# A change to a kernel

A Trainium2 kernel in raw Bass. Each change is traced through the code before it is run; then its result is given, and at the end why.

## The inputs

From the reference program:

~~~python
D_MODEL = 1024
BATCH = 1
SEQ = 512
DEPTH = 2
N_MIXERS = 2
N_POOL_GROUPS = 4
POOL_GROUP = D_MODEL // N_POOL_GROUPS
POOL_WINDOWS = (2, 4, 8, 16)
N_HEADS = 16
QK_NOPE = 64
QK_ROPE = 32
V_HEAD = 64
Q_LORA = D_MODEL // 4
KV_LORA = D_MODEL // 8
ROPE_THETA = 10000.0
D_FF = 11 * D_MODEL // 4
Q_BLOCK = 128
EPS = 1e-6
N_MOD = 9
N_POOL_LAYERS = (DEPTH + 1) // 2
N_MLA_LAYERS = DEPTH // 2
ATTN_SCALE = (QK_NOPE + QK_ROPE) ** -0.5
HEAD_DIM = 64
SB_HEADS = 8
SB_WIDTH = SB_HEADS * HEAD_DIM
NSA_HEADS = 8
NSA_KV_HEADS = 2
NSA_GROUP = NSA_HEADS // NSA_KV_HEADS
NSA_WIDTH = NSA_HEADS * HEAD_DIM
NSA_KV_WIDTH = NSA_KV_HEADS * HEAD_DIM
NSA_BRANCHES = 3
CMP_LEN = 32
CMP_STRIDE = 16
CMP_HIDDEN = 256
SEL_BLOCK = 64
SEL_TOP_N = 8
WINDOW = 512
NORM_EPS = 1e-6
FORCED_BONUS = 1e4
NEG_INF = -1e30
N_IN = 4 * SB_WIDTH + NSA_WIDTH + 6 * NSA_KV_WIDTH + NSA_BRANCHES * NSA_HEADS + NSA_WIDTH + 2 * D_MODEL
_drawn_inputs = setup_inputs
def setup_inputs(seed=0):
    out = dict(first_inputs(seed))
    for name, value in second_inputs(seed + 1).items():
        if name != "x":
            out[name + "_2"] = value
    return out
def setup_inputs(seed=0):
    import zlib
    import numpy as np
    out = dict(_drawn_inputs(seed))
    spreads = {}
    factors = {'pool_b': 3.956,
     'mla_q_norm': 6.183,
     'norm_g_2': 8.0,
     'q_norm_g_2': 8.0,
     'k_norm_g_2': 8.0,
     'cmp_pe_2': 8.0,
     'cmp_b1_2': 8.0}
    for name, (base, spread) in spreads.items():
        noise = np.random.default_rng([zlib.crc32(name.encode()), seed]).standard_normal(out[name].shape)
        drawn = base * np.exp(spread * noise) if base else spread * noise
        out[name] = __import__('jax').numpy.asarray(drawn.astype(out[name].dtype))
    for name, factor in factors.items():
        out[name] = (out[name] * factor).astype(out[name].dtype)
    return out
~~~

## The kernel

This version passes the check below. Parts that the changes do not touch are left out, as marked.

~~~python
from contextlib import ExitStack
import numpy as np
import concourse.bass as bass
from concourse import mybir
ALU = mybir.AluOpType
ACT = mybir.ActivationFunctionType
AXX = mybir.AxisListType.X
F32 = mybir.dt.float32
F32R = mybir.dt.float32r
I32 = mybir.dt.int32
P = 128
D = 1024
S = 512
# ... lines 14 to 17 left out
RAW, RING, LEAD = 2, 4, 2
# ... lines 19 to 22 left out
ATTN_SCALE = 96 ** -0.5
# ... lines 24 to 30 left out
        self.sem, self.values, self.planned, self.given = sem, {}, 0, 0
# ... lines 32 to 39 left out
    def at(self, label):
        return self.values[label]
    def give(self, instruction, label):
        self.given += 1
        assert self.values[label] == self.given, (label, self.values[label], self.given)
        instruction.then_inc(self.sem, 1)
# ... lines 46 to 50 left out
        self.tile, self.sem, self.count, self.free = tile, sem, 0, None
# ... lines 52 to 54 left out
class Chain:
    def __init__(self, engine, sem):
        self.engine, self.sem, self.n = engine, sem, 0
    def link(self, instruction):
        instruction.then_inc(self.sem, 1)
        self.n += 1
    def sync(self):
        self.engine.wait_ge(self.sem, self.n)
    def step(self, instruction):
        self.link(instruction)
        self.sync()
class Columns:
    def __init__(self):
        self.at, self.n = {}, 0
    def add(self, name, n):
        self.at[name] = self.n
# ... lines 71 to 81 left out
def kernel_program(nc, stream, ada, xT, params, consts, constsr, pool_band, mla_rope, rope_cst,
                   pos, w2, held, out, NU):
    col = param_columns()
    with ExitStack() as ctx:
        top = [(nc.sbuf_base + 63) // 64 * 64]
        def at(name, shape, dt=F32):
            size = 4 * int(np.prod(shape[1:]))
            made = nc.alloc_sbuf_tensor_at(name, shape, dt, offset=top[0])
            top[0] += (size + 31) // 32 * 32
            return made
# ... lines 92 to 101 left out
        std = at("std", [P, S])
        rstd_base = top[0]
        rstd = at("rstd", [P, S])
        ta_base = top[0]
        ta = at("ta", [P, 2, S])
        tb = at("tb", [P, 2, S])
# ... lines 108 to 148 left out
        square_tiles = [sq[:, 0], sq[:, 1], std[:], rstd[:], ta[:, 0], ta[:, 1], tb[:, 0], tb[:, 1]]
# ... lines 150 to 182 left out
        psum = ctx.enter_context(nc.psum_tensor("psum", [P, 8, S], F32))
        def sem(name):
            return ctx.enter_context(nc.semaphore(name))
# ... lines 186 to 196 left out
        hi_ready, lo_ready, lo_begun = sem("hi_ready"), sem("lo_ready"), sem("lo_begun")
# ... lines 198 to 201 left out
        prod = Signal(sem("products"))
        evac = Signal(sem("evacuated"))
        evac_hi = Signal(sem("evacuated_hi"))
        sq_ready = Signal(sem("squares"))
        sums = Signal(sem("sums"))
# ... lines 207 to 216 left out
        scaled = Signal(sem("scaled"))
        part_hi = Signal(sem("part_hi"))
        h_ready = Signal(sem("h_ready"))
        value = Signal(sem("values"))
        full = Signal(sem("h_in_full"))
        combined = Signal(sem("combined"))
        combined_hi = Signal(sem("combined_hi"))
        combined_lo = Signal(sem("combined_lo"))
        summed = Signal(sem("weights_summed"))
        added = sem("weights_added")
# ... lines 227 to 233 stand in the diff
        def bank(g):
            return psum[:, g % 4]
        class Cursor:
            u, g, d, r, added = 0, 4, 0, 0, 0
        cur = Cursor()
        source, home, negated = {}, {}, set()
        def plan_loads(first, end):
            for u in range(first, end):
                slot = raw_slots[cur.r % RAW]
                home[u] = (slot, slot.free, cur.d)
                source[u] = (slot.tile, slot.sem, slot.plan())
                slot.free = (lo_ready, u + 1)
# ... lines 246 to 261 left out
        FFNS = ("ffn0", "ffn1", "ffn2", "ffn3")
        def plan_pre(L):
            if L in FULL:
                if L == "ffn0":
                    sq_ready.plan(*[(L, "pre", c) for c in range(NC)])
                    x_squares.plan((L, "pre"))
                    sums.plan((L, "pre", NC - 1))
                else:
                    for c in (NC - 2, NC - 1):
                        x_squares.plan((L, "pre", c))
                        sums.plan((L, "pre", c))
# ... lines 273 to 278 left out
        def plan_post(L):
# ... lines 280 to 284 left out
            sums.plan((F, "y"), (F, "xy"), (F, "z"))
# ... lines 286 to 291 left out
        def plan_ffn(L):
# ... lines 293 to 306 left out
            if L == "ffn0":
                plan_loads(u, u + 2)
                for v, slot in ((u + 2, pair_slots[2]), (u + 3, pair_slots[0])):
                    home[v] = (slot, None, cur.d)
                    source[v] = (slot.tile, slot.sem, slot.plan())
                    slot.free = (lo_ready, v + 1)
# ... lines 313 to 317 left out
            for j in range(PAIRS):
# ... lines 319 to 330 left out
                plan_pair_load(L, j, "a21", z, d + 2, None, (lo_ready, u + 5))
                plan_pair_load(L, j, "a22", b, d + 3, None, (lo_ready, u + 6))
                plan_pair_load(L, j, "last", w, d + 3, u + 6, (lo_ready, u + 7))
# ... lines 334 to 372 left out
        def split_hi(act, u):
            if u >= own["units"]:
                return
            tile, ready, count = source[u]
            act.wait_ge(ready, count)
            if u >= RING:
                act.wait_ge(prod.sem, prod.at(("u", u - RING)))
            act.activation(w_hi[:, u % RING], tile, ACT.Copy,
                           scale=-1.0 if u in negated else 1.0).then_inc(hi_ready, 1)
        def split_lo(dve, u, early=False):
            if not early and (own["by_gpsimd"] <= u < own["ffn3", "u"] + LEAD or u >= own["by_gpsimd_2"] - LEAD):
                return
            if u == own["ffn3", "u"] + LEAD:
                dve.wait_ge(lo_ready, u)
            dve.wait_ge(hi_ready, u + 1)
            low = w_hi[:, u % RING].bitcast(F32)
            if u in negated:
                op = dve.scalar_tensor_tensor(out=w_lo[:, u % RING], in0=source[u][0], scalar=-1.0, in1=low,
                                              op0=ALU.mult, op1=ALU.subtract)
            else:
                op = dve.tensor_tensor(w_lo[:, u % RING], source[u][0], low, ALU.subtract)
            op.then_inc(lo_ready, 1)
        def low_gpsimd(pool, u):
            pool.wait_ge(hi_ready, u + 1)
            pool.tensor_tensor(w_lo[:, u % RING], source[u][0], w_hi[:, u % RING].bitcast(F32),
                               ALU.subtract).then_inc(lo_ready, 1)
        def lows_gpsimd(pool, first, end):
            pool.wait_ge(lo_ready, first)
            for u in range(first, end):
                low_gpsimd(pool, u)
# ... lines 403 to 407 left out
        def three_passes(pe, dst, weights, moving, first=True, last=True, skip=False):
# ... lines 409 to 423 left out
        def dense_first(pe, L, u, g, units, lag=0):
            first = range(units if lag == 0 else 3)
            pe.wait_ge(part_hi.sem, part_hi.at((L, 0)))
            for m in first:
                pe.wait_ge(lo_ready, u + m + 1)
# ... lines 429 to 435 left out
            for k in range(1, NC + lag):
                if k < NC:
                    pe.wait_ge(h_ready.sem, h_ready.at((L, k)))
                for m in range(units):
# ... lines 440 to 442 left out
                    if c == 0:
                        pe.wait_ge(lo_ready, u + m + 1)
# ... lines 445 to 449 left out
        def dense(pe, u, g):
            pe.wait_ge(lo_ready, u + 1)
# ... lines 452 to 462 left out
        def column_sums(pe, squares, b, place, first=False):
# ... lines 464 to 479 left out
        def first_squares_act(act):
            for c in range(NC):
                if c % 2 == 0:
                    act.wait_ge(x_loaded[c // 2], 16)
                sq_ready.give(act.activation(square_tiles[c], X[:, c], ACT.Square, scale=1.0 / 32), ("ffn0", "pre", c))
# ... lines 485 to 488 left out
            act.activation(silu_row[:, 0:S], psum[:, 0], ACT.Copy)
            act.activation(silu_row[:, S:D], psum[:, 1], ACT.Copy).then_inc(row_ready, 1)
            full_root_act(act, "ffn0")
        def first_squares_dve(dve, order):
            total = square_tiles[0]
            dve.wait_ge(sq_ready.sem, sq_ready.at(("ffn0", "pre", 0)))
            for c in range(1, NC):
                dve.wait_ge(sq_ready.sem, sq_ready.at(("ffn0", "pre", c)))
                op = dve.tensor_tensor(total, total, square_tiles[c], ALU.add)
                if c < NC - 1:
                    order.step(op)
                else:
                    x_squares.give(op, ("ffn0", "pre"))
        def full_root_act(act, L):
            act.wait_ge(sums.sem, sums.at((L, "pre", NC - 1)))
            roots.give(act.activation(stat[:, 3], sum_columns(4, 0), ACT.Sqrt, bias=eps[:, 0:1]), (L, "pre"))
        def full_pe(pe, L):
            pe.wait_ge(x_squares.sem, x_squares.at((L, "pre")))
            sums.give(column_sums(pe, square_tiles[0], 4, 0, first=True), (L, "pre", NC - 1))
        def gathered_pe(pe, L):
            for part, c in enumerate((NC - 2, NC - 1)):
                pe.wait_ge(x_squares.sem, x_squares.at((L, "pre", c)))
                sums.give(column_sums(pe, sq[:, part], 4, 0, first=(part == 0)), (L, "pre", c))
        def gather_dve(dve, order, L, c):
# ... lines 513 to 515 left out
            if c == 0:
                order.link(square(sq[:, 0]))
            elif c < NC - 1:
                order.step(square(sq[:, 1]))
                added = dve.tensor_tensor(sq[:, 0], sq[:, 0], sq[:, 1], ALU.add)
                if c < NC - 2:
                    order.step(added)
# ... lines 523 to 534 left out
        def pre_act(act, L, shift=None, between=None):
            for c in range(NC):
                act.wait_ge(scaled.sem, scaled.at((L, c)))
                if shift is None:
                    op = act.activation(h_hi[:, c], tb[:, c % 2], ACT.Copy)
                else:
                    op = act.activation(h_hi[:, c], tb[:, c % 2], ACT.Identity, bias=mod[:, shift, c:c + 1])
                part_hi.give(op, (L, c))
                if L in FFNS:
                    full.give(act.activation(h_full[:, c], tb[:, c % 2], ACT.Identity, bias=mod[:, shift, c:c + 1]),
# ... lines 545 to 551 left out
        def negate_act(act, L, c):
            act.wait_ge(full.sem, full.at((L, c)))
            act.activation(t_sum[:, T3, c // 2], h_full[:, c, HALF:S], ACT.Copy, scale=-1.0).then_inc(parts_negated, 1)
        def scale_dve(dve, L, c, columns):
# ... lines 556 to 559 left out
            scaled.give(dve.scalar_tensor_tensor(out=tb[:, c % 2], in0=X[:, c], scalar=columns[:, c:c + 1],
                                                 in1=psum[:, 5], op0=ALU.mult, op1=ALU.mult), (L, c))
        def low_dve(dve, L, c, shift):
            dve.wait_ge(part_hi.sem, part_hi.at((L, c)))
            if shift is None:
                op = dve.tensor_tensor(h_lo[:, c], tb[:, c % 2], h_hi[:, c].bitcast(F32), ALU.subtract)
            else:
                op = dve.scalar_tensor_tensor(out=h_lo[:, c], in0=tb[:, c % 2], scalar=mod[:, shift, c:c + 1],
                                              in1=h_hi[:, c].bitcast(F32), op0=ALU.add, op1=ALU.subtract)
            h_ready.give(op, (L, c))
        def column_dve(dve, own_order, to, gains, index, weight=1.0):
            dve.wait_ge(mod_biased, index - 1)
            own_order.step(dve.scalar_tensor_tensor(out=to[:], in0=mod[:, index], scalar=1.0, in1=gains,
                                                    op0=ALU.add, op1=ALU.mult))
            if weight != 1.0:
                own_order.step(dve.tensor_scalar(to[:], to[:], weight, None, ALU.mult))
        def pre_dve(dve, L, columns, shift=None):
# ... lines 577 to 582 left out
        def post_chunk_act(act, L, n, g, y, scale=1.0 / 32, bias=0.0):
            F = (L, "post")
            units_ahead = n == NC - 1 and ahead(L) is not None
            if units_ahead:
                split_hi(act, ahead(L))
# ... lines 588 to 596 left out
            to_y, to_z = ((std[:], tb[:, 0]) if n == 0 else (ta[:, 0], ta[:, 1]) if n == NC - 1
                          else (tile[:, 0], tile[:, 1]))
            act.activation(to_y, bank(g + n), ACT.Square, scale=scale, bias=bias).then_inc(sq_ready.sem, 1)
            if units_ahead:
                split_hi(act, ahead(L) + 1)
            act.activation(to_z, y(n), ACT.Square, scale=1.0 / 32).then_inc(sq_ready.sem, 1)
            if n == NC - 1:
                sq_ready.give_loop(F, 2 * NC)
        def post_chunk_dve(dve, own_order, L, n, g, y):
# ... lines 606 to 608 left out
            if units_ahead and L != "mla":
                split_lo(dve, ahead(L), early=True)
# ... lines 611 to 673 left out
        def post_act(act, L):
            F = (L, "post")
            act.wait_ge(sums.sem, sums.at((F, "y")))
# ... lines 677 to 679 left out
        def post_dve(dve, own_order, L, y, after, columns, shift):
# ... lines 681 to 684 left out
            dve.wait_ge(sums.sem, sums.at((F, "z")))
# ... lines 686 to 848 left out
        def pair_pe(pe, L, j):
            u = own[L, j]
            of_a, of_b, of_c = pair_banks(j)
            def product(r, b, moving, first):
                pe.wait_ge(lo_ready, u + r + 1)
# ... lines 854 to 884 left out
        def first_chunks_pe(pe, L, u0, g0):
            late = {2: (0, 1), 3: (2,), 4: (3,), 5: (4,), 6: (5,), 7: (6, 7)}
            def chunk(m, c):
                if c == 0:
                    pe.wait_ge(lo_ready, u0 + m + 1)
# ... lines 890 to 905 left out
        def ffn_pe(pe, L):
# ... lines 907 to 922 left out
            for k in range(24):
                n, m = divmod(k, 3)
                ks = range(8 * m, min(8 * m + 8, NF))
                pe.wait_ge(lo_ready, u1 + k + 1)
# ... lines 927 to 1000 left out
        def ffn_act(act, L, shift):
# ... lines 1002 to 1017 left out
            for q in range(2):
                combine_hi_act(act, L, (T2, T3)[q])
                if q == 0:
                    act.activation(t_sum[:, T4], t_sum[:, T2], ACT.Copy).then_inc(t2_copied, 1)
# ... lines 1022 to 1110 left out
        def combine_t4_dve(dve, L):
            dve.wait_ge(t2_copied, FFNS.index(L) + 1)
            combined.give(dve.tensor_tensor(t_sum[:, T4], t_sum[:, T4], h_full[:, 1:NC:2, 0:HALF], ALU.subtract), (L, T4))
        def combine_lo_dve(dve, L, x):
            dve.wait_ge(combined_hi.sem, combined_hi.at((L, x)))
            if x == T2:
                dve.wait_ge(t2_copied, FFNS.index(L) + 1)
# ... lines 1118 to 1216 left out
        def pool_pe(pe, L):
            u, g = own[L, "u"], own[L, "g"]
            for group in range(4):
                pair, half = divmod(group, 2)
                s = (u + pair) % RING
                pe.wait_ge(lo_ready, u + pair + 1)
# ... lines 1223 to 1276 left out
        def pool_dve(dve, own_order, L):
            b, scale = col.at["pool_b"], col.at["pool_scale"]
# ... lines 1279 to 1362 left out
        def softmax_act(act, L, A, extra):
            last = 4 * A["tasks"]
            def hi(k):
# ... lines 1366 to 1371 left out
                turned_hi.give(act.activation(
                    A["place"](0, t, rows, n, i),
                    psum[0:rows, 6 + k % 2, 0:n * P].rearrange("p (a n) -> p a n", n=P), ACT.Copy), (L, k))
# ... lines 1375 to 1391 left out
        def softmax_dve(dve, order, L, A, extra):
# ... lines 1393 to 1402 left out
            def scale(k):
# ... lines 1404 to 1407 left out
                order.step(dve.reciprocal(r, small[:, 2, k % 4:k % 4 + 1]))
# ... lines 1409 to 1423 left out
            for k in range(last):
                maximum(k + 1)
                scale(k)
# ... lines 1427 to 1439 left out
        def evac_split_act(act, g, hi, factor=1.0):
            act.wait_ge(prod.sem, prod.at(("g", g)))
            evac_hi.give(act.activation(hi, bank(g), ACT.Copy, scale=factor), g)
# ... lines 1443 to 1455 left out
        qr_hi = at("qr_hi", [P, 4, S], F32R)
        qr_lo = at("qr_lo", [P, 4, S], F32R)
# ... lines 1458 to 1463 left out
        lat = at("lat", [P, 4, S])
        mrope = at("mrope", [P, 2, S])
# ... lines 1466 to 1473 left out
        def plan_mla(L):
# ... lines 1475 to 1485 left out
            for n in ("nq", "nkv"):
                for signal in (sums, roots, inverses, spread):
                    signal.plan((L, n))
            part_hi.plan((L, "zeros"))
            for c in range(2):
                scaled.plan((L, "cq", c))
                part_hi.plan((L, "cq", c))
                h_ready.plan((L, "cq", c))
# ... lines 1494 to 1496 left out
            sums.plan((L, "rot", "k"))
# ... lines 1498 to 1507 left out
            for c in range(4):
                for signal in (sums, scaled, part_hi, h_ready):
# ... lines 1510 to 1583 left out
        def mla_extra(L):
            def product(pe, kind, p):
                g, u = own[L, "events"][kind, p], own[L, "unit_of"](kind, p)
                free_bank(pe, g)
                pe.wait_ge(lo_ready, u + 1)
# ... lines 1589 to 1604 left out
            def high(act, kind, p):
# ... lines 1606 to 1608 left out
                if kind == "v":
# ... lines 1610 to 1612 left out
                    evac_hi.give(act.activation(vt_hi[:, p % 2, :, 0:3:2, :], values_view(g), ACT.Copy), g)
                elif kind == "pv":
                    evac_split_act(act, g, on_hi[:, p])
                else:
                    act.wait_ge(prod.sem, prod.at(("g", g)))
                    for side, (rows, slot, hi, _) in enumerate(heads(kind, p)):
                        op = act.activation(hi[rows, slot], bank(g)[rows], ACT.Copy,
                                            scale=ATTN_SCALE if kind == "q" else 1.0)
                    evac_hi.give(op, g)
            def low(dve, kind, p):
# ... lines 1623 to 1630 left out
                else:
                    for rows, slot, hi, lo in heads(kind, p):
                        op = dve.scalar_tensor_tensor(out=lo[rows, slot], in0=bank(g)[rows],
                                                      scalar=ATTN_SCALE if kind == "q" else 1.0,
# ... lines 1635 to 1637 left out
            def run(eng, who, k, phase=0):
# ... lines 1639 to 1644 left out
                else:
                    t, i = divmod(k, 4)
                    p, at_ = t // 2, (t % 2, i)
                    if who == "act" and phase == 1 and k == 4 * 12 + 1:
                        split_hi(eng, own[L, "wo"])
# ... lines 1650 to 1669 left out
        def rope_sp(sp, L):
            for p in range(HEADS // 2):
                sp.wait_ge(h_ready.sem, h_ready.at((L, "rot", p // 2)))
                if p >= 2:
                    sp.wait_ge(scores.sem, scores.at((L, 4 * (2 * p - 3) + 3)))
                for t in (2 * p, 2 * p + 1):
                    src, to = ROPE_ROWS[t % 4]
                    for a, b in ((qt_hi, qr_hi), (qt_lo, qr_lo)):
                        sp.dma_start(a[to:to + 32, t % 4].bitcast(F32), b[src:src + 32, t // 4].bitcast(F32)).then_inc(rope_moved[p % 2], 16)
        ROTARY_BANKS = (7, 4)
        def rotary(r):
            return ta[:, r] if r < 2 else turned_q[:, r - 2]
        def mla_pe(pe, L):
            u, g = own[L, "u"], own[L, "g"]
            dense_first(pe, L, u, g, 4)
            for c in range(3):
                pe.wait_ge(sq_ready.sem, sq_ready.at((L, "n", c)))
                mm = column_sums(pe, (sq[:, 0], sq[:, 1], ta[:, 0])[c], (4, 4, 7)[c], 0, first=(c != 1))
                if c:
                    sums.give(mm, (L, ("nq", "nkv")[c - 1]))
            spread_pe(pe, (L, "nq"), 2, 6)
            spread_pe(pe, (L, "nkv"), 5, 5)
            pe.wait_ge(stage_loaded, own[L, "loaded"])
            pe.wait_ge(evac.sem, evac.at(("g", g + 3)))
            sums.give(pe.matmul(psum[:, 4], mconst[:], lat[:, 3], start=True, stop=True), (L, "rot", "k"))
            u, g = u + 4, g + 4
            pe.wait_ge(h_ready.sem, h_ready.at((L, "cq", 1)))
            pe.wait_ge(lo_ready, u + 1)
            for c in range(4):
                free_bank(pe, g + c)
                mm = three_passes(pe, bank(g + c), unit_blocks(u, (2 * c, 2 * c + 1)),
                                  chunks_of(cq_hi, cq_lo, (0, 1)))
# ... lines 1702 to 1708 stand in the diff
                          (L, "rot", r))
                if r == 1:
                    first_products(pe, "pe", -1)
            pe.wait_ge(scaled.sem, scaled.at((L, "rot", 3)))
            softmax_pe(pe, L, mla_attention, mla_extra(L))
            u, g = own[L, "wo"], own[L, "wog"]
            pe.wait_ge(evac.sem, evac.at(("g", own[L, "events"]["pv", 6])))
            for n in range(NC):
                pe.wait_ge(lo_ready, u + n + 1)
                free_bank(pe, g + n)
# ... lines 1719 to 1731 left out
        def split_value_act(act, label, src, hi, factor=1.0):
            act.wait_ge(scaled.sem, scaled.at(label))
            part_hi.give(act.activation(hi, src, ACT.Copy, scale=factor), label)
        def split_value_dve(dve, label, src, hi, lo):
            dve.wait_ge(part_hi.sem, part_hi.at(label))
            h_ready.give(dve.tensor_tensor(lo, src, hi.bitcast(F32), ALU.subtract), label)
        def mla_act(act, order, L):
            u, g = own[L, "u"], own[L, "g"]
            def zeros(c):
                tile = (qt_hi, qt_lo, kt_hi, kt_lo)[c // 2]
                rows, first = ((slice(96, 128), 0), (slice(0, 32), 1))[c % 2]
                act.activation(tile[rows, first:4:2], ones[rows, 0:1].unsqueeze(2).broadcast_to((32, 2, S)), ACT.Copy, scale=0.0)
            pre_act(act, L, 12, between=zeros)
            for tile in (vt_hi, vt_lo):
                op = act.activation(tile[:, :, :, 1, :].rearrange("p a b n -> p (a b) n"),
                                    ones[:, 0:1].unsqueeze(2).broadcast_to((P, 8, 64)), ACT.Copy, scale=0.0)
            part_hi.give(op, (L, "zeros"))
            act.dma_start(mrope[:], mla_rope).then_inc(stage_loaded, 16)
            act.dma_start(mconst[:], consts[:, PERM32 * P:(PERM32 + 1) * P]).then_inc(stage_loaded, 16)
            for c in range(3):
                act.wait_ge(evac.sem, evac.at(("g", g + c)))
                sq_ready.give(act.activation((sq[:, 0], sq[:, 1], ta[:, 0])[c], lat[:, c], ACT.Square,
                                             scale=1.0 / 16 if c < 2 else P ** -0.5), (L, "n", c))
            split_hi(act, u + 4)
            for n, b, row in (("nq", 4, 1), ("nkv", 7, 3)):
                act.wait_ge(sums.sem, sums.at((L, n)))
                roots.give(act.activation(stat[:, row], sum_columns(b, 0), ACT.Sqrt, bias=eps[:, 0:1]), (L, n))
# ... lines 1759 to 1775 stand in the diff
            out_act(act, L, u, g, y_mla_block)
        def out_act(act, L, u, g, y):
            preload(act, ACT.Sqrt)
            for n in range(NC):
                split_hi(act, u + n + LEAD)
                post_chunk_act(act, L, n, g, y)
            post_act(act, L)
        def rotate_dve(dve, order, label, src, cos, sin, swapped, dst):
            order.step(dve.tensor_tensor(dst, src, cos, ALU.mult))
            dve.wait_ge(sums.sem, sums.at(label))
            order.step(dve.tensor_tensor(std[:, :dst.shape[1]], swapped, sin, ALU.mult))
            scaled.give(dve.tensor_tensor(dst, dst, std[:, :dst.shape[1]], ALU.add), label)
        def mla_dve(dve, order, L):
            u, g = own[L, "u"], own[L, "g"]
            for k in range(3):
                dve.wait_ge(prod.sem, prod.at(("g", g + k)))
                evac.give(dve.tensor_copy(lat[:, k], bank(g + k)), ("g", g + k))
# ... lines 1793 to 1796 left out
            dve.wait_ge(prod.sem, prod.at(("g", g + 3)))
            evac.give(dve.tensor_copy(lat[:, 3], bank(g + 3)), ("g", g + 3))
            dve.wait_ge(spread.sem, spread.at((L, "nq")))
            for c in range(2):
                scaled.give(dve.scalar_tensor_tensor(out=ta[:, c], in0=lat[:, c], scalar=par[:, qn + c:qn + c + 1],
                                                     in1=psum[:, 6], op0=ALU.mult, op1=ALU.mult), (L, "cq", c))
            dve.wait_ge(spread.sem, spread.at((L, "nkv")))
            scaled.give(dve.scalar_tensor_tensor(out=tb[:, 0], in0=lat[:, 2], scalar=par[:, kn:kn + 1],
                                                 in1=psum[:, 5], op0=ALU.mult, op1=ALU.mult), (L, "kv"))
            for c in range(2):
                split_value_dve(dve, (L, "cq", c), ta[:, c], cq_hi[:, c], cq_lo[:, c])
# ... lines 1808 to 1842 stand in the diff
            split_lo(dve, u + 1)
            out_dve(dve, order, L, u, g, y_mla_block)
            follow(dve, order, L, y_mla_block)
        def out_dve(dve, order, L, u, g, y):
            post_columns(dve, order, L)
            for n in range(NC):
                split_lo(dve, u + n + LEAD)
                post_chunk_dve(dve, order, L, n, g, y)
        TAB = S + 32
        top[0] = region
        ya_hi = at("ya_hi", [P, 4, S], F32R)
# ... lines 1854 to 1968 left out
        def merged_a(n):
            return ma_first[:, n] if n < 4 else (ma_tail[:], std[:], zb[:, 0], zb[:, 1])[n - 4]
# ... lines 1971 to 1977 left out
        def plan_hybrid(l):
# ... lines 1979 to 2053 left out
            for n in range(ITEMS):
                sq_ready.plan((L, "n", n))
                sums.plan((L, "rot", n))
# ... lines 2057 to 2059 left out
            sums.plan((L, "n", 6), (L, "rot", 6))
# ... lines 2061 to 2125 left out
        def natural_pe(pe, u, g, per_unit, width, units_of, between=None):
            for m in range(units_of):
                if m and between is not None:
                    between(m)
                pe.wait_ge(lo_ready, u + m + 1)
# ... lines 2131 to 2217 left out
        def sb_act(act, order, L):
            def exps(m):
                if m < 16:
# ... lines 2221 to 2223 left out
                    for src, to in sb_spans(L, m):
                        order.link(act.activation(sb_t[:, to], src, ACT.Abs))
# ... lines 2226 to 2315 left out
                    pe.wait_ge(h_ready.sem, h_ready.at((L, "rot", 6)))
# ... lines 2317 to 2360 left out
        def merge_pe(pe, L, k):
            for x in range(MERGE_STEP * k, MERGE_STEP * (k + 1)):
# ... lines 2363 to 2365 left out
                if n == 0:
                    pe.wait_ge(lo_ready, u + 1)
# ... lines 2368 to 2393 left out
        def merge_low_dve(dve, u, part):
# ... lines 2395 to 2403 left out
            else:
                op.then_inc(lo_ready, 1)
        def merge_dve(dve, L, k):
# ... lines 2407 to 2413 left out
            for f in range(len(MERGE)):
                if f == 0 or MERGE[f - 1][2] != MERGE[f][2]:
                    part = k - 1 - MERGE_FIRST[f] // MERGE_STEP
                    if part in (0, 1):
                        if f == 0 and part == 0:
                            dve.wait_ge(lo_ready, own[L, "uf"] + LEAD)
# ... lines 2420 to 2486 left out
        def item_act(act, l, n):
            L, g = ("hy", l), own[("hy", l), "gb"] + B_Q + n
            act.wait_ge(prod.sem, prod.at(("g", g)))
            if n >= 2:
                act.wait_ge(sums.sem, sums.at((L, "rot", n - 2)))
# ... lines 2492 to 2505 left out
        def item_sine_dve(dve, order, L, n):
            dve.wait_ge(sums.sem, sums.at((L, "rot", n)))
# ... lines 2508 to 2510 left out
        def roots_act(act, L):
            act.wait_ge(sums.sem, sums.at((L, "rot", ITEMS - 1)))
# ... lines 2513 to 2525 left out
                pe.wait_ge(scaled.sem, scaled.at((L, "rot", n - 2)))
# ... lines 2527 to 2532 left out
                dve.wait_ge(h_ready.sem, h_ready.at((L, "rot", n - 2)))
                order.sync()
            dve.wait_ge(spread.sem, spread.at((L, "n", n)))
            scaled.give(dve.tensor_tensor(item_scaled(n), item(n)[1], psum[:, 6 + n % 2], ALU.mult), (L, "rot", n))
# ... lines 2537 to 2539 left out
            act.wait_ge(scaled.sem, scaled.at((L, "rot", n)))
# ... lines 2541 to 2548 left out
            dve.wait_ge(part_hi.sem, part_hi.at((L, "rot", n)))
# ... lines 2550 to 2571 left out
        def key_root_act(act, L):
            act.wait_ge(sums.sem, sums.at((L, "n", 6)))
# ... lines 2574 to 2588 left out
        def key_rotate_dve(dve, order, L):
# ... lines 2590 to 2592 left out
            dve.wait_ge(sums.sem, sums.at((L, "rot", 6)))
            order.step(dve.tensor_tensor(scratch, psum[:, 6, 0:32], rsin[:, S:S + 32], ALU.mult))
            scaled.give(dve.tensor_tensor(dst, dst, scratch, ALU.add), (L, "rot", 6))
        def key_hi_act(act, L):
            act.wait_ge(scaled.sem, scaled.at((L, "rot", 6)))
# ... lines 2598 to 2601 left out
            dve.wait_ge(part_hi.sem, part_hi.at((L, "rot", 6)))
# ... lines 2603 to 2608 left out
        def hybrid_pe(pe, l):
# ... lines 2610 to 2630 left out
            def hidden(kv, m):
# ... lines 2632 to 2636 left out
                pe.wait_ge(lo_ready, v + 1)
# ... lines 2638 to 2695 left out
            pe.wait_ge(h_ready.sem, h_ready.at((L, "rot", ITEMS - 1)))
            softmax_pe(pe, L, attention, nsa_extra(L))
            u, g = own[L, "uc"], own[L, "gc"]
            early = -g % 4
            pe.wait_ge(evac.sem, evac.at(("g", own[L, "ng", 6])))
            pe.wait_ge(lo_ready, u + early // 2 + 1)
# ... lines 2702 to 2708 left out
            for n in range(NC):
                pe.wait_ge(lo_ready, u + n // 2 + 1)
# ... lines 2711 to 2717 left out
            pe.wait_ge(lo_ready, u + 1)
# ... lines 2719 to 2725 left out
            for n in range(1, NC):
                pe.wait_ge(lo_ready, u + n + 1)
# ... lines 2728 to 2732 left out
        def hybrid_act(act, order, l, before):
# ... lines 2734 to 2736 left out
            if l == 1:
                split_hi(act, u + 2)
                full_root_act(act, L)
                split_hi(act, u + 3)
# ... lines 2741 to 2747 left out
            for c in range(8):
                split_hi(act, u + c + RING)
                if l == 0 and c == 1:
                    act.wait_ge(stage_loaded, own[L, "loaded0"])
                    part_hi.give(act.activation(crr[:], cload[:], ACT.Copy), "crr")
# ... lines 2753 to 2758 left out
                for rows, side in SIDES:
                    op = act.activation(sb_keys(c - 4)[0][rows, side], bank(g + c)[rows], ACT.Copy)
                evac_hi.give(op, g + c)
            for c in range(4):
                split_hi(act, u + 8 + c + RING)
# ... lines 2764 to 2766 left out
            for m in range(3):
                split_hi(act, u + 12 + m + RING)
            for t in range(4):
                act.wait_ge(prod.sem, prod.at(("g", g + 12 + t)))
                evac_hi.give(act.activation(
                    va_hi[:, t, :, 0:3:2, :], bank(g + 12 + t).rearrange("p (a b n) -> p a b n", a=4, b=2),
                    ACT.Copy), g + 12 + t)
# ... lines 2774 to 2780 left out
            def trig(k):
                act.wait_ge(scaled.sem, scaled.at((L, "angle", k)))
                value.give(act.activation((rsin, rcos)[k][:], flat((tb, sq)[k], TAB), ACT.Sin), (L, "trig", k))
# ... lines 2784 to 2792 left out
            def high(p):
                split_hi(act, u + p)
            part_hi.give(act.activation(pick[0:2 * ITEMS].rearrange("p (a b) -> p a b", b=64),
                                        ident[0:2 * ITEMS, 0:2 * ITEMS].unsqueeze(2).broadcast_to((2 * ITEMS, 2 * ITEMS, 64)),
                                        ACT.Copy), (L, "pick"))
# ... lines 2798 to 2805 left out
            split_value_act(act, (L, "f", 0), f_sum[0][:], f_hi[:])
            high(7)
            split_value_act(act, (L, "f", 1), f_sum[1][:], f1_hi[:])
# ... lines 2809 to 2834 left out
            for t in range(4):
                act.wait_ge(prod.sem, prod.at(("g", g + G_N + t)))
                evac_hi.give(act.activation(
                    nv[:, t, :, 0:4:3, :],
                    bank(g + G_N + t)[:, 0:256].rearrange("p (a b n) -> p a b n", a=2, b=2), ACT.Copy), g + G_N + t)
# ... lines 2840 to 2855 left out
            evac_hi.give(act.activation(vc[0:NCMP, 0:4:3, :],
                                        bank(g + G_W[1])[0:NCMP, 0:P].rearrange("p (a n) -> p a n", a=2),
                                        ACT.Copy), g + G_W[1])
# ... lines 2859 to 2861 left out
            for n in range(NC):
                if n % 2 == 0:
                    split_hi(act, u + n // 2 + LEAD)
                split_value_act(act, (L, "mg", n), sq[:, n % 2], mg_hi[:, n], 0.5)
            u = own[L, "ud"]
            preload(act, ACT.Sqrt)
            for n in range(NC):
                split_hi(act, u + n + LEAD)
        def tables_dve(dve, order, L):
            a, t = flat(ta, TAB), flat(pn, TAB)
            dve.wait_ge(stage_loaded, own[L, "loaded1"])
            order.step(dve.tensor_copy(a[:, 0:S], posi[:]))
            order.step(dve.tensor_reduce(t[:, 0:32], a[:, 0:S].rearrange("p (a b) -> p a b", b=16), AXX, ALU.add))
            order.link(dve.tensor_scalar(a[:, S + 31:S + 32], t[:, 31:32], 1.0 / 32, None, ALU.mult))
            order.step(dve.tensor_tensor(a[:, S:S + 31], t[:, 0:31], t[:, 1:32], ALU.add))
            order.step(dve.tensor_scalar(a[:, S:S + 31], a[:, S:S + 31], 1.0 / 32, None, ALU.mult))
            order.step(dve.tensor_scalar(a, a, rc[:, 0:1], None, ALU.mult))
# ... lines 2879 to 2883 left out
            for k in range(2):
                r = flat((tb, sq)[k], TAB)
                order.step(dve.tensor_scalar(t, a, 1 / two_pi, 0.25 * k, ALU.mult, ALU.add))
                order.step(dve.tensor_scalar(t, t, magic, None, ALU.add))
                order.step(dve.tensor_scalar(t, t, magic, None, ALU.subtract))
                order.step(dve.scalar_tensor_tensor(out=r, in0=t, scalar=-c1, in1=a, op0=ALU.mult, op1=ALU.add))
                order.step(dve.scalar_tensor_tensor(out=r, in0=t, scalar=-c2, in1=r, op0=ALU.mult, op1=ALU.add))
                order.step(dve.scalar_tensor_tensor(out=r, in0=t, scalar=-c3, in1=r, op0=ALU.mult, op1=ALU.add))
                if k:
                    order.step(dve.tensor_scalar(r, r, two_pi / 4, None, ALU.add))
                scaled.give(dve.tensor_scalar(r, r, 3.1415925, -3.1415925, ALU.min, ALU.max), (L, "angle", k))
            dve.wait_ge(value.sem, value.at((L, "trig", 1)))
            order.step(dve.tensor_scalar(rsin[:], rsin[:], rc[:, 1:2], None, ALU.mult))
        def hybrid_dve(dve, order, l):
# ... lines 2898 to 2904 left out
            order.link(dve.memset(va_hi[:, :, :, 1, :].bitcast(F32), 0.0))
            order.step(dve.memset(va_lo[:, :, :, 1, :].bitcast(F32), 0.0))
            for c in range(8):
                if c < 4:
# ... lines 2909 to 2911 left out
                    order.link(dve.memset(ka[rows, :, 1 - c // 2, 1 - side].bitcast(F32), 0.0))
                    if c < DVE_LOWS:
                        if c == 0:
                            dve.wait_ge(lo_ready, u + RING)
                        split_lo(dve, u + RING + c, early=True)
# ... lines 2917 to 2936 left out
            order.link(dve.memset(kcf[:], 0.0))
            order.link(dve.memset(kc_hi[:].bitcast(F32), 0.0))
            order.link(dve.memset(kc_lo[:].bitcast(F32), 0.0))
            scaled.give(dve.memset(vc[:].bitcast(F32), 0.0), (L, "vc"))
            order.step(dve.memset(halves[:], 0.0))
            order.link(dve.memset(halves[0:64, 10:11], 1.0))
            order.link(dve.memset(halves[64:128, 11:12], 1.0))
            c = col.at["q_norm_2"] + l
            order.link(dve.tensor_scalar(qgain[:], par[:, c:c + 1], 0.125, None, ALU.mult))
            order.sync()
            tables_dve(dve, order, L)
            for kv in range(2):
                dve.wait_ge(prod.sem, prod.at(("g", g + kv)))
                for side in range(2):
                    for odd in range(2):
                        op = dve.tensor_copy(zk[64 * odd:64 * odd + 64, kv, side],
                                             bank(g + kv)[64 * side:64 * side + 64, odd:S:2])
                        if side + odd < 2:
                            order.link(op)
                evac.give(op, ("g", g + kv))
            for kv in range(2):
                pe_col = col.at["cmp_pe"] + 32 * l + 16 * kv
                dve.wait_ge(evac.sem, evac.at(("g", g + kv)))
                for side in range(2):
                    for a in range(2):
# ... lines 2962 to 2968 left out
                        else:
                            order.link(op)
            for kv in range(2):
                split_value_dve(dve, (L, "f", kv), f_sum[kv][:], (f_hi, f1_hi)[kv][:], (f_lo, f1_lo)[kv][:])
# ... lines 2973 to 3003 left out
            for t in range(4):
                dve.wait_ge(evac_hi.sem, evac_hi.at(g + G_N + t))
                order.link(dve.tensor_tensor(
# ... lines 3007 to 3014 left out
            for t in range(4):
                op = dve.tensor_scalar(gt[:, t, 0:8], gt[:, t, 0:8], rc[:, 2 + t:3 + t], None, ALU.mult)
                if t < 3:
                    order.link(op)
# ... lines 3019 to 3053 left out
            for n in range(NC):
                split_lo(dve, u + n + LEAD)
# ... lines 3056 to 3066 left out
        plan_ffn("ffn3")
# ... lines 3068 to 3072 left out
        own["by_gpsimd"] = own["mla", "u"] + 2 * LEAD
        own["by_gpsimd_2"] = own[("hy", 0), "u"] + 2 * LEAD
        block = ctx.enter_context(nc.Block())
        @block.sync
        def _(sp):
# ... lines 3078 to 3093 left out
            for u in range(own["mla", "u"], own["ffn3", "u"]):
# ... lines 3095 to 3097 left out
            ffn_sp(sp, "ffn3")
            for u in range(own[("hy", 0), "u"], own["units"]):
                fetch(sp, u)
            for c in range(NC):
                sp.wait_ge(*stream_ready(last, c))
                sp.dma_start(out[:, c], X[:, c]).then_inc(stored, 16)
            sp.wait_ge(stored, 16 * NC)
        @block.gpsimd
        def _(pool):
            ffn_pool(pool, "ffn0")
# ... lines 3108 to 3114 stand in the diff
                if l:
                    lows_gpsimd(pool, first, by_dve)
                merge_units = own[("hy", l), "uf"] + LEAD
                lows_gpsimd(pool, by_dve + DVE_LOWS, merge_units)
                first = merge_units + MERGE_UNITS
            lows_gpsimd(pool, first, own["units"])
        @block.tensor
        def _(pe):
            pe.wait_ge(c_loaded, 32)
            ffn_pe(pe, "ffn0")
            pool_pe(pe, "pool")
# ... lines 3126 to 3128 left out
            ffn_pe(pe, "ffn3")
# ... lines 3130 to 3132 left out
        def _(act):
# ... lines 3134 to 3138 left out
            split_hi(act, 0)
            split_hi(act, 1)
# ... lines 3141 to 3145 left out
            ffn_act(act, "ffn3", 15)
            hybrid_act(act, order, 0, "ffn3")
            hybrid_act(act, order, 1, ("hy", 0))
        @block.vector
        def _(dve):
# ... lines 3151 to 3164 left out
            ffn_dve(dve, order, "ffn3", gains(1, 2), 15)
            hybrid_dve(dve, order, 0)
            hybrid_dve(dve, order, 1)
def mla_units(units, blocks, w_in, w_uq, w_uk, w_uv, w_o):
    f = np.float32
    rotary = np.tile(w_in[:, 384:416], (1, 4))
    latents = blocks(np.concatenate([w_in[:, :384], rotary], 1))
# ... lines 3172 to 3179 left out
def hybrid_units(units, blocks, w_in, cmp_w1, w_up_a, w_up_b, w_out):
# ... lines 3181 to 3192 left out
    def by_rows(m, per):
# ... lines 3194 to 3196 left out
        for k in range(0, NC, per):
            part = b[k:k + per].transpose(1, 0, 2).reshape(P, -1)
            made.append(np.concatenate([part, np.zeros((P, UNIT - part.shape[1]), f)], 1))
# ... lines 3200 to 3212 left out
def constants():
# ... lines 3214 to 3216 left out
    def rotation(width):
        m = np.zeros((P, P), f)
# ... lines 3219 to 3223 left out
    cmp_mask = np.zeros((P, 4, 32), f)
# ... lines 3225 to 3232 left out
    windows = np.zeros((4, S, S + 2 * EDGE), f)
    for g, w in enumerate((2, 4, 8, 16)):
        first, end = np.maximum(pos - w // 2, 0), np.minimum(pos + w // 2, S)
# ... lines 3236 to 3251 left out
def kernel(x, c, ada_w, ada_b, norm_g, ffn_w_in, ffn_w_out, pool_w, pool_b, pool_scale, mla_w_in,
# ... lines 3253 to 3263 left out
    def units(b):
        b = b.reshape(-1, P, P)
        n = -(-len(b) // 8)
        if len(b) % 8:
            b = np.concatenate([b, np.zeros((8 * n - len(b), P, P), f)])
# ... lines 3269 to 3272 left out
        first = units(np.stack([gate, up], 1)[:2])
# ... lines 3274 to 3303 left out
    gap = np.zeros((2, 2, P, 64), f)
# ... lines 3305 to 3316 left out
~~~

## The check

Each version is built for the chip and then run in the instruction-level simulator with its race detector on. The run must end, and the outputs must be finite and agree with the reference within bounds. A version can fail by a data race, a semaphore race, a deadlock, NaN or inf, wrong values, a read of memory that it has not written, or a refusal by the build. The simulator fills memory that was never written with NaN and refuses most reads of bytes that still belong to an earlier tile. The race detector takes semaphore waits and drains, with what follows from them, as order. Queue order serves between TensorE's matmuls and transposes, except in the row-tile case below; on another engine it does not order a compute instruction's write after an earlier compute instruction's read, whatever the distance. It also counts as data races, when nothing orders them, two engines on one PSUM bank and 32-partition quadrant, reads included; two matmuls from different row tiles of one tiling mode into one bank and quadrant; and two Pool instructions in which different Q7 cores both read or both write the same 16 partitions, the cores being counted from each operand's start partition. A wait on an engine's compute instruction covers its earlier compute instructions. Most reads of SBUF or PSUM bytes last written under another tensor's name are refused, padding included.

## Change 1, to the kernel above

~~~diff
--- before.py
+++ after.py
@@ -227,7 +227,7 @@
         snap = Signal(sem("products_kept"))
         joined = Signal(sem("products_joined"))
         parts_negated, odd_added = sem("parts_negated"), sem("odd_added")
-        t2_copied = sem("t2_copied")
+        t2_copied, rotary_copied = sem("t2_copied"), sem("rotary_copied")
         a_hi_ready = Signal(sem("a_hi_ready"))
         a_ready = Signal(sem("a_ready"))
         own = {}
@@ -1702,7 +1702,7 @@
                 prod.give(mm, ("u", u) if c == 3 else ("g", g + c))
             first_products = mla_extra(L)
             for r in range(4):
-                pe.wait_ge(evac.sem, evac.at(("g", g + r)))
+                pe.wait_ge(rotary_copied, r + 1)
                 if r:
                     pe.wait_ge(scaled.sem, scaled.at((L, "rot", r - 2 if r >= 2 else "k")))
                 sums.give(pe.matmul(psum[:, ROTARY_BANKS[r % 2]], mconst[:], rotary(r), start=True, stop=True),
@@ -1759,17 +1759,27 @@
             for c in range(2):
                 split_value_act(act, (L, "cq", c), ta[:, c], cq_hi[:, c])
             split_value_act(act, (L, "kv"), tb[:, 0], kv_hi[:])
+            u, g = u + 4, g + 4
+            def copy_rotary(r):
+                act.wait_ge(prod.sem, prod.at(("g", g + r)))
+                act.activation(rotary(r), bank(g + r), ACT.Copy, scale=ATTN_SCALE).then_inc(rotary_copied, 1)
+            split_hi(act, u + 1)
+            act.wait_ge(h_ready.sem, h_ready.at((L, "cq", 1)))
+            copy_rotary(0)
+            split_hi(act, u + 2)
+            copy_rotary(1)
             act.wait_ge(scaled.sem, scaled.at((L, "rot", "k")))
             for rows, first in ((slice(64, 96), 0), (slice(32, 64), 1)):
                 op = act.activation(kt_hi[rows, first:4:2], tb[rows, 1:2].broadcast_to((32, 2, S)), ACT.Copy)
             part_hi.give(op, (L, "rot", "k"))
-            u, g = u + 4, g + 4
-            for k in range(1, 5):
-                split_hi(act, u + k)
+            copy_rotary(2)
+            copy_rotary(3)
+            split_hi(act, u + 3)
             for r in range(4):
                 if r == 2:
                     mla_extra(L)(act, "act", -1)
-                split_value_act(act, (L, "rot", r), tb[:, r % 2], qr_hi[:, r])
+                split_value_act(act, (L, "rot", r), lat[:, r], qr_hi[:, r])
+            split_hi(act, u + 4)
             softmax_act(act, L, mla_attention, mla_extra(L))
             u, g = own[L, "wo"], own[L, "wog"]
             split_hi(act, u + 1)
@@ -1808,35 +1818,41 @@
             split_value_dve(dve, (L, "kv"), tb[:, 0], kv_hi[:], kv_lo[:])
             dve.wait_ge(stage_loaded, own[L, "loaded"])
             rotate_dve(dve, order, (L, "rot", "k"), lat[:, 3], mrope[:, 0], mrope[:, 1], psum[:, 4], tb[:, 1])
+            u, g = u + 4, g + 4
+            def by_cosine(r):
+                dve.wait_ge(prod.sem, prod.at(("g", g + r)))
+                evac.give(dve.scalar_tensor_tensor(out=lat[:, r], in0=bank(g + r), scalar=ATTN_SCALE, in1=mrope[:, 0],
+                                                   op0=ALU.mult, op1=ALU.mult), ("g", g + r))
+            def by_sine(r):
+                dve.wait_ge(sums.sem, sums.at((L, "rot", r)))
+                order.step(dve.tensor_tensor((std, rstd)[r % 2][:], psum[:, ROTARY_BANKS[r % 2]], mrope[:, 1],
+                                             ALU.mult))
+                dve.wait_ge(evac.sem, evac.at(("g", g + r)))
+                scaled.give(dve.tensor_tensor(lat[:, r], lat[:, r], (std, rstd)[r % 2][:], ALU.add),
+                            (L, "rot", r))
+            dve.wait_ge(lo_ready, u + 1)
+            split_lo(dve, u + 1, early=True)
+            by_cosine(0)
+            by_cosine(1)
+            split_lo(dve, u + 2, early=True)
+            by_cosine(2)
+            by_cosine(3)
+            by_sine(0)
+            by_sine(1)
             dve.wait_ge(part_hi.sem, part_hi.at((L, "rot", "k")))
             for rows, first in ((slice(64, 96), 0), (slice(32, 64), 1)):
                 op = dve.tensor_tensor(kt_lo[rows, first:4:2], tb[rows, 1:2].broadcast_to((32, 2, S)),
                                        kt_hi[rows, first:4:2].bitcast(F32), ALU.subtract)
             h_ready.give(op, (L, "rot", "k"))
-            u, g = u + 4, g + 4
-            for r in range(4):
-                dve.wait_ge(prod.sem, prod.at(("g", g + r)))
-                evac.give(dve.tensor_scalar(rotary(r), bank(g + r), ATTN_SCALE, None, ALU.mult), ("g", g + r))
-            def by_cosine(r):
-                dve.wait_ge(evac.sem, evac.at(("g", g + r)))
-                dve.wait_ge(h_ready.sem, h_ready.at((L, "rot", r - 2 if r >= 2 else "k")))
-                order.link(dve.tensor_tensor(tb[:, r % 2], rotary(r), mrope[:, 0], ALU.mult))
-            def by_sine(r):
-                dve.wait_ge(sums.sem, sums.at((L, "rot", r)))
-                order.step(dve.tensor_tensor((std, rstd)[r % 2][:], psum[:, ROTARY_BANKS[r % 2]], mrope[:, 1],
-                                             ALU.mult))
-                scaled.give(dve.tensor_tensor(tb[:, r % 2], tb[:, r % 2], (std, rstd)[r % 2][:], ALU.add),
-                            (L, "rot", r))
-            for first in (0, 2):
-                by_cosine(first)
-                by_cosine(first + 1)
-                by_sine(first)
-                by_sine(first + 1)
-                if first == 2:
-                    dve.wait_ge(part_hi.sem, part_hi.at((L, "zeros")))
-                    mla_extra(L)(dve, "dve", -1)
-                for r in (first, first + 1):
-                    split_value_dve(dve, (L, "rot", r), tb[:, r % 2], qr_hi[:, r], qr_lo[:, r])
+            split_lo(dve, u + 3, early=True)
+            for r in (0, 1):
+                split_value_dve(dve, (L, "rot", r), lat[:, r], qr_hi[:, r], qr_lo[:, r])
+            dve.wait_ge(part_hi.sem, part_hi.at((L, "zeros")))
+            mla_extra(L)(dve, "dve", -1)
+            by_sine(2)
+            by_sine(3)
+            for r in (2, 3):
+                split_value_dve(dve, (L, "rot", r), lat[:, r], qr_hi[:, r], qr_lo[:, r])
             softmax_dve(dve, order, L, mla_attention, mla_extra(L))
             u, g = own[L, "wo"], own[L, "wog"]
             split_lo(dve, u)
@@ -3108,7 +3124,8 @@
             add_squares_gpsimd(pool, "pool")
             ffn_pool(pool, "ffn1")
             ffn_pool(pool, "ffn2")
-            lows_gpsimd(pool, own["by_gpsimd"], own["ffn3", "u"] + LEAD)
+            lows_gpsimd(pool, own["by_gpsimd"], own["by_gpsimd"] + 1)
+            lows_gpsimd(pool, own["by_gpsimd"] + 4, own["ffn3", "u"] + LEAD)
             ffn_pool(pool, "ffn3")
             for l in range(2):
                 by_dve = own[("hy", l), "u"] + RING
~~~

### Trace

1. Hunks in order.
- H1: new semaphore `rotary_copied`.
- H2 (`mla_pe`): rotary matmul r waits `rotary_copied >= r + 1` in place of `evac ("g", g + r)`; it reads `rotary(r)` and writes bank 7 or 4.
- H3 (`mla_act`): new `copy_rotary(r)`, ScalarE reads `bank(g + r)`, writes `rotary(r)`, increments `rotary_copied`. New wait on `h_ready (L,"cq",1)`. `split_hi` of u+1..u+4 is spread out. The `qr_hi` source moves from `tb` to `lat[:, r]`.
- H4 (`mla_dve`): the `tensor_scalar` evacuation goes. `by_cosine(r)` reads `bank(g + r)`, writes `lat[:, r]`, gives `evac`. `by_sine` adds into `lat[:, r]`. VectorE does `split_lo` of u+1, u+2, u+3. The `kt_lo` block and `mla_extra(L)(dve, "dve", -1)` move.
- H5 (GpSimd): the low-half range is cut in two.

2. Units. Let U = `own["mla","u"]`. `by_gpsimd` = U + 2·LEAD = U+4, which is also u after `u, g = u + 4, g + 4`. GpSimd now does unit U+4, then U+8 onward. VectorE does U+5, U+6, U+7. Every unit is covered once.

3. Can different increments meet a `lo_ready` wait?
- GpSimd: `pool.wait_ge(lo_ready, first)` at U+4, then unit U+4 lifts the count to U+5.
- VectorE: `dve.wait_ge(lo_ready, u + 1)` waits for U+5, then gives U+6, U+7, U+8.
- GpSimd's second call waits for U+8, which only VectorE's third increment reaches.

The two engines never increment in the same window, so the suspicion closes. Each `split_lo` waits `hi_ready, u + 1`, and `split_hi` still runs U+4, U+5, U+6, U+7, U+8 in ascending order, so that count keeps its meaning.

4. The projection banks. Let g be the shifted value. `mla_pe` writes `bank(g + c)` for c = 0..3, that is `psum[:, (g + c) % 4]`, four distinct banks among 0 to 3, each `[128, 512]` fp32 and so all four quadrants. It gives `prod.give(mm, ("u", u) if c == 3 else ("g", g + c))`. The alias between `("g", g+3)` and `("u", u)` is set in left-out lines; the removed loop already waited on `("g", g + r)` for r = 3, so the label resolves.

5. Readers of `bank(g + r)`. Before the change one engine read it, VectorE in `dve.tensor_scalar(rotary(r), bank(g + r), ...)`. After the change there are two:
- ScalarE: `act.activation(rotary(r), bank(g + r), ACT.Copy, scale=ATTN_SCALE)`, behind `act.wait_ge(prod.sem, prod.at(("g", g + r)))`.
- VectorE: `dve.scalar_tensor_tensor(out=lat[:, r], in0=bank(g + r), ...)`, behind `dve.wait_ge(prod.sem, prod.at(("g", g + r)))`.

Both wait on the same TensorE event. The Trainium skill, "PSUM — Partial Sum Buffer", states that two engines on one bank and quadrant collide even when both only read, and the check counts this as a data race. Does any chain order one read after the other?

6. r = 0, ScalarE after VectorE? The waits ahead of `copy_rotary(0)` are `scaled (L,"kv")`, those of `split_hi(u+1)`, `h_ready (L,"cq",1)` and `prod g`. The latest VectorE instruction covered is `split_value_dve` of `cq` 1, which precedes `by_cosine(0)` in VectorE's program. No order this way.

7. r = 0, VectorE after ScalarE? The waits ahead of `by_cosine(0)`, beside `stage_loaded`, which is raised by DMAs that ScalarE issues before `copy_rotary(0)`:
- `part_hi (L,"kv")`: ScalarE's `kv_hi` copy, before `copy_rotary(0)`.
- `sums (L,"rot","k")`: a matmul issued before the projection.
- `lo_ready >= U+5`: GpSimd's unit U+4, which follows `split_hi(act, u + 4)` of the unshifted u, far earlier on ScalarE.
- `hi_ready >= U+6` inside `split_lo(dve, u + 1)`: given by `split_hi(act, u + 1)`, which is printed two lines before `copy_rotary(0)`.
- `prod g`: TensorE has not yet waited on `rotary_copied`.

None covers `copy_rotary(0)`. The two reads of `bank(g)` are unordered on every schedule.

8. The other trips. ScalarE's order is hi(U+5), copy 0, hi(U+6), copy 1, `kt_hi`, copy 2, copy 3, hi(U+7). VectorE's order is lo(U+5), cos 0, cos 1, lo(U+6), cos 2, cos 3.
- r = 1: cos 1 has only the waits of step 7 plus `prod g+1`. Copy 1 waits for nothing on VectorE beyond `cq`. Unordered.
- r = 2 and r = 3: lo(U+6) waits `hi_ready >= U+7`, which covers ScalarE up to hi(U+6), so copy 0 only. Copies 2 and 3 follow `scaled (L,"rot","k")`, given by `rotate_dve` before cos 0. Unordered in both directions.

All four banks carry the conflict.

9. Can a deadlock come before it? hi(U+5) waits on its load and on `prod ("u", U+1)`, from `dense_first`. The load's slot is freed by an earlier `lo_ready` value; with RAW = 2 that is about U+4, reached before GpSimd starts, though the fetch lines are left out. TensorE needs `h_ready cq 1` and `lo_ready >= U+5`, neither of which depends on the new instructions. `free_bank` is left out; the earlier `evac` labels for those banks are given at the top of `mla_dve`. Both reads of `bank(g)` are reachable.

10. Signal counts. `Signal.give` asserts plan order. In the new code `scaled` goes k, 0, 1, 2, 3; `evac` goes g..g+3; `h_ready` goes k, 0, 1, 2, 3; `part_hi` goes k, 0..3. These match the old sequences. `mla_extra` on VectorE gives `evac` after g+3 in both versions. No assertion follows from the printed lines.

11. New SBUF accesses.
- Copies 0 and 1 overwrite `ta[:, r]`, last read by `split_value_dve` for `cq`; the new `h_ready (L,"cq",1)` wait covers both, and through `part_hi` it covers ScalarE's own reads.
- `by_cosine` overwrites `lat[:, r]`. VectorE's reads of `lat[:, 0..2]` and `lat[:, 3]` precede an `order.step` in `rotate_dve`. ScalarE's squares are covered by `part_hi`, and the matmul on `lat[:, 3]` by `sums (L,"rot","k")`.
- `by_sine(r)` waits `evac (g + r)` before adding to `lat[:, r]`.
- `by_sine(0)` writes `std` after the last add of `rotate_dve` read it. `sums (rot,0)` follows copy 0 only, and lo(U+6)'s wait does not reach `scaled k`; the `evac` wait comes after the write. This is a second candidate for an unordered write after read on one engine, met later than step 7.

12. Operand legality. `by_cosine` has one PSUM tensor input and one SBUF input, with an immediate scalar. `copy_rotary` reads PSUM and writes `rotary(r)`, as VectorE did with the same destination. One extra semaphore is small growth; the total cannot be formed from the printed lines.

13. Later bank reuse. `first_products(pe, "pe", -1)` comes after the r = 1 rotary matmul, with `rotary_copied >= 2` seen. Its `free_bank` relies on `evac`, which now covers VectorE's read alone. A product landing in `bank(g + 2)` or `bank(g + 3)` could be unordered with copies 2 and 3; the bank choice is left out.

14. Weighing. The ScalarE and VectorE reads of `bank(g)` in steps 5 to 7 have no ordering chain on any schedule, are reached before any possible stall, and repeat for r = 1, 2, 3. The `std` overwrite and the bank reuse rank below, being later and of the same kind. The forecast is a data race, a PSUM bank conflict between `copy_rotary(0)` and `by_cosine(0)`.

Verdict before the run: it fails with a data race (chance of passing: 4 in 100).

### Result

The version failed with a data race.

~~~text
PsumBankConflict: PSUM bank conflict (core 0): DVE READ(psum) and the earlier Activation READ(psum) both use PSUM bank 0, partitions 0-31, and nothing orders them: the earlier instruction is Activation instruction #747 and engine DVE is only synchronized with Activation instructions through #746.
Prior Instruction I-22393 : ACT Activation wait:S[products]>=315 out=[dt.float32@ta_58_set:[[1024, 128], [1, 512]]] in=[dt.float32@psum_set:[[4096, 128], [1, 512]], 0, 0.10206207261596575, 0] func=ActivationFunctionType.Copy  update:S[rotary_copied]++1
Current Instruction I-28128 : DVE TensorScalarPtr wait:S[products]>=315 out=[dt.float32@lat_117_set:[[2048, 128], [1, 512]]] in=[dt.float32@psum_set:[[4096, 128], [1, 512]], 0.10206207261596575, dt.float32@mrope_118_set:[[1024, 128], [1, 512]]] op0=AluOpType.mult reverse0=False op1=AluOpType.mult reverse1=False apply_transpose=False is_tensor_scalar_addr=False is_scalar_tensor_tensor=True is_tensor_tensor_scan=False negate_second_output=False  update:S[evacuated]++1
~~~

## Trying a fix

Steps 5 to 7 found this: Activation #747 is `copy_rotary(0)`, the DVE read is `by_cosine(0)`, both behind `products >= 315` on bank 0. DVE reaches only #746, `split_hi(act, u + 1)`. Waiting on `rotary_copied` in `by_cosine` orders all four trips and makes `evac` cover both readers.

~~~diff
--- before.py
+++ after.py
@@ -1822,4 +1822,5 @@
             def by_cosine(r):
                 dve.wait_ge(prod.sem, prod.at(("g", g + r)))
+                dve.wait_ge(rotary_copied, r + 1)
                 evac.give(dve.scalar_tensor_tensor(out=lat[:, r], in0=bank(g + r), scalar=ATTN_SCALE, in1=mrope[:, 0],
                                                    op0=ALU.mult, op1=ALU.mult), ("g", g + r))
~~~

Each VectorE bank read now follows its ScalarE copy, so `evac` frees a bank for both readers. Copies 2 and 3 follow `scaled (L,"rot","k")`, so `by_cosine(3)` also orders the reuse of `std` in `by_sine(0)`. No cycle appears: ScalarE's waits before copy 3 are met before the cosines or by TensorE. The main risk is the late `split_hi(act, u + 4)`, should the first products in left-out lines need that unit, or a scratch tile whose order came from removed waits. Chance of passing: 77 in 100.

The patched version passed the check.

The run confirms that the wait orders each bank's two reads and that no stall or further race follows under the check; the patched version was not run on a chip. The patch cures the fault. It gives up only a start of `by_cosine(r)` before copy r completes; the `prod` wait beside it is now redundant. The risk named for `split_hi(act, u + 4)`, a guess at left-out lines, did not show.

## Why change 1 failed

The deciding rule is in the Trainium skill, "PSUM — Partial Sum Buffer": two engines may not touch one bank and quadrant at once, even when both only read. The earlier kernel was safe because one VectorE `tensor_scalar` was the only reader.

A chip would likely be harmed (not run): both engines are released by the same count, and the skill page reports `PSUM_COLLISION` and wrong read data when such reads overlap.

The trace in hindsight. Steps 5 to 7 decided it, naming the reported pair.

Step 11 holds on `std`: in the failing version no printed wait orders the write in `by_sine(0)` after the last add of `rotate_dve`, and the run stopped before it. The patched version closes that gap already at `by_cosine(2)`, ahead of `by_sine(0)`: it waits `rotary_copied >= 3`, and copy 2 follows ScalarE's `scaled (L,"rot","k")` wait.

It also closes step 13's doubt, since `evac` now follows the copy. Steps 4, 9 and 13 rested on left-out lines (label alias, fetch, `free_bank`); the message confirms step 9: both reads were reached.

To carry over. When a PSUM evacuation is split so that ScalarE and VectorE both read the same bank and quadrant, check for a wait, or a chain of waits through other engines, that puts one read after the other; a wait of both on the producing matmul alone leaves them unordered.
